# A change to a kernel

A Trainium2 kernel in raw Bass for eight cores. Each change is traced through the code before it is run; then its result is given, and at the end why.

## The inputs

From the reference program:

~~~python
D_MODEL = 2048
BATCH = 8
SEQ = 2048
DEPTH = 1
M_HEADS = 4
M_DH = 256
M_W = M_HEADS * M_DH
CONV_K = 4
CHUNK = 64
A_HEADS = 8
A_NOPE = 128
A_ROPE = 64
A_DV = 128
A_DQK = A_NOPE + A_ROPE
A_W = A_HEADS * A_DV
Q_LORA = 512
KV_LORA = 512
ROPE_THETA = 10000.0
Q_BLOCK = 128
N_MEM = 256
C_HEADS = 4
C_DH = 256
C_W = C_HEADS * C_DH
N_BRANCH = 3
EPS = 1e-6
IN_SPLITS = (2 * M_W, M_W, M_W, M_W, M_HEADS, M_HEADS,
             Q_LORA, KV_LORA, A_ROPE, A_W,
             C_W, C_W,
             N_BRANCH * D_MODEL)
IN_DIM = sum(IN_SPLITS)
kernel_name = "hybrid_mlstm_mla_memory_gated"
def setup_inputs(seed: int = 0) -> dict:
    key = jax.random.key(seed)
    ks = jax.random.split(key, 24)
    f32 = jnp.float32
    def nrm(k, shape, fan_in):
        return jax.random.normal(k, shape, f32) * (fan_in ** -0.5)
    def gain(k, shape):
        return 1.0 + 0.02 * jax.random.normal(k, shape, f32)
    x = jax.random.normal(ks[0], (BATCH, SEQ, D_MODEL), f32)
    mem = jax.random.normal(ks[1], (BATCH, N_MEM, D_MODEL), f32)
    start = jax.random.randint(ks[2], (BATCH, 1), 0, 4096, dtype=jnp.int32)
    positions = start + jnp.arange(SEQ, dtype=jnp.int32)[None, :]
    return {
        "x": x,
        "mem": mem,
        "positions": positions,
        "w_in": nrm(ks[3], (DEPTH, D_MODEL, IN_DIM), D_MODEL),
        "b_igate": 0.1 * jax.random.normal(ks[4], (DEPTH, M_HEADS), f32),
        "b_fgate": 3.0 + 3.0 * jax.random.uniform(ks[5], (DEPTH, M_HEADS), f32),
        "conv_w": nrm(ks[6], (DEPTH, CONV_K, 2 * M_W), CONV_K),
        "conv_b": 0.02 * jax.random.normal(ks[7], (DEPTH, 2 * M_W), f32),
        "mh_norm": gain(ks[8], (DEPTH, M_W)),
        "cq_norm": gain(ks[9], (DEPTH, Q_LORA)),
        "w_uq": nrm(ks[10], (DEPTH, Q_LORA, A_HEADS * A_DQK), Q_LORA),
        "ckv_norm": gain(ks[11], (DEPTH, KV_LORA)),
        "w_ukv": nrm(ks[12], (DEPTH, KV_LORA, A_HEADS * (A_NOPE + A_DV)), KV_LORA),
        "mem_norm": gain(ks[13], (DEPTH, D_MODEL)),
        "w_mem_kv": nrm(ks[14], (DEPTH, D_MODEL, 2 * C_W), D_MODEL),
        "w_br_m": nrm(ks[15], (DEPTH, M_W, D_MODEL), M_W),
        "w_br_a": nrm(ks[16], (DEPTH, A_W, D_MODEL), A_W),
        "w_br_c": nrm(ks[17], (DEPTH, C_W, D_MODEL), C_W),
        "w_out": nrm(ks[18], (DEPTH, D_MODEL, D_MODEL), D_MODEL),
        "norm": gain(ks[19], (DEPTH, D_MODEL)),
        "final_norm": gain(ks[20], (D_MODEL,)),
    }
~~~

## The kernel

This version passes the check below. Parts that the changes do not touch are left out, as marked.

~~~python
import math
import contextlib
import itertools
import numpy as np
import concourse.bass as bass
import concourse.mybir as mybir
from concourse.bass_utils import run_bass_kernel_spmd
F32 = mybir.dt.float32
BF16 = mybir.dt.bfloat16
I32 = mybir.dt.int32
AF = mybir.ActivationFunctionType
ALU = mybir.AluOpType
S = 2048
D = 2048
# ... lines 15 to 23 left out
MM = 0.2133
# ... lines 25 to 35 left out
class FW:
# ... lines 37 to 65 left out
    def wait_res(self, e, res):
        for k, v in res.w.items():
            self.wait(e, k, v)
# ... lines 69 to 101 left out
    def op(self, e, fn, reads=(), writes=(), accs=()):
# ... lines 103 to 107 left out
    def dma(self, q, out, in_, reads=(), writes=(), accs=()):
        self._deps(q, reads, writes, accs)
        d = self.dq[q]
        i = d["i"]
        d["i"] = (i + 1) % len(d["sems"])
        key = (q, i)
        if d["vals"][i]:
            self.wait(q, key, d["vals"][i])
        ins = self.eng[q].dma_start(out=out, in_=in_)
        d["vals"][i] += 16
        ins.then_inc(d["sems"][i], 16)
        self._mark(q, key, d["vals"][i], reads, writes, accs)
# ... lines 120 to 129 left out
        self.mem, self.h, self.a, self.b = mem, h, a, b
        self.rs = [Res(inherit) for _ in range(n)]
# ... lines 132 to 137 left out
    def alloc(self, name, shape, dt, n=1, top=False):
        sz = int(np.prod(shape[1:])) * (2 if dt == BF16 else 4)
        sz = (sz + 31) // 32 * 32
        fit = [i for i, (a, b) in enumerate(self.free) if b - a >= sz]
        assert fit, ("no room for", name, sz, self.free)
        i = fit[-1] if top else fit[0]
        a, b = self.free.pop(i)
        if top:
            t0 = b - sz
            rest = [(a, t0)]
        else:
            t0 = a
            rest = [(a + sz, b)]
        self.free[i:i] = [x for x in rest if x[1] > x[0]]
        inh = {}
        for (ta, tb, ev) in self.tomb:
            if ta < t0 + sz and t0 < tb:
                for k, v in ev.items():
                    inh[k] = max(inh.get(k, 0), v)
        self.n += 1
        h = self.nc.alloc_sbuf_tensor_at("%s_%d" % (name, self.n), list(shape), dt, offset=t0)
        return Tile(self, h, t0, t0 + sz, n, inh)
# ... lines 160 to 177 left out
class Ring:
    def __init__(self, items):
        self.items, self.i = list(items), 0
    def next(self):
        x = self.items[self.i % len(self.items)]
        self.i += 1
        return x
def build():
# ... lines 186 to 197 left out
    gf_d = din("g_final", [128, D])
# ... lines 199 to 219 left out
    KRT_d = dscr("KRT", [128, S])
# ... lines 221 to 223 left out
    QNT_d = dscr("QNT", [1024, S])
    QRT_d = dscr("QRT", [512, S])
    KNT_d = dscr("KNT", [1024, S])
    VA_d = dscr("VA", [8, 128, 16, 128])
    TRG_d = dscr("TRG", [3, 128, 512], F32)
    BH_d = dscr("BH", [16, 4, 128], F32)
    HMT_d = dscr("HMT", [2, 128, 4, 2048])
# ... lines 231 to 233 left out
    def dr(*key):
        if key not in dres:
            dres[key] = Res()
        return dres[key]
    with contextlib.ExitStack() as es:
        fw = FW(nc, es)
        mem = Mem(nc, 16512, 229344)
        banks = [(es.enter_context(nc.psum_tensor("bk%d" % i, [128, 512], F32)), Bank()) for i in range(8)]
        DB = Ring(banks[0:4])
        SB = banks[2:8]
        def b16(bk, k):
            return bk[:].bitcast(BF16).rearrange("p (k n) -> p k n", k=k)
        def mm(bk, r_bk, o, lhsT, rhs, start, stop, reads):
            fw.op("pe", lambda e: e.matmul(bk[o] if not isinstance(o, bass.AP) else o, lhsT=lhsT, rhs=rhs, start=start, stop=stop),
                  reads=reads, writes=[r_bk])
        def act(out, in_, func, reads, writes, accs=(), **kw):
            fw.op("act", lambda e: e.activation(out=out, in_=in_, func=func, **kw), reads=reads, writes=writes, accs=accs)
        def copy(eng, out, in_, reads, writes, accs=()):
            if eng == "act":
                fw.op("act", lambda e: e.copy(out=out, in_=in_), reads=reads, writes=writes, accs=accs)
            else:
                fw.op(eng, lambda e: e.tensor_copy(out=out, in_=in_), reads=reads, writes=writes, accs=accs)
        def tt(eng, out, in0, in1, op, reads, writes, accs=()):
            fw.op(eng, lambda e: e.tensor_tensor(out=out, in0=in0, in1=in1, op=op), reads=reads, writes=writes, accs=accs)
        def ts(eng, out, in0, s1, s2, op0, op1, reads, writes, accs=()):
            fw.op(eng, lambda e: e.tensor_scalar(out=out, in0=in0, scalar1=s1, scalar2=s2, op0=op0, op1=op1) if op1 is not None else
                  e.tensor_scalar(out=out, in0=in0, scalar1=s1, scalar2=None, op0=op0), reads=reads, writes=writes, accs=accs)
        def stt(out, in0, sc, in1, op0, op1, reads, writes, accs=()):
# ... lines 262 to 275 left out
        def evac_copy(out, in_, reads, writes, accs=()):
            alt[0] += 1
            copy("act" if alt[0] % 2 else "dve", out, in_, reads, writes, accs)
        def tiles(name, cnt, shape, dt, **kw):
            return [mem.alloc("%s%d" % (name, i), shape, dt, **kw) for i in range(cnt)]
        marks = set()
        RC = Res()
        identb = mem.alloc("identb", [128, 128], BF16)
        identf = mem.alloc("identf", [128, 128], F32)
        mneg = mem.alloc("mneg", [128, 128], BF16)
# ... lines 286 to 378 left out
        P = {}
        def p0_gen():
# ... lines 381 to 393 left out
            cur = {}
# ... lines 395 to 399 left out
            def step(x=None, c=None):
# ... lines 401 to 407 left out
                if c:
                    which, t_, bk, r_bk = c
# ... lines 410 to 582 left out
        def trig_spread():
            cosT = P["cos"] = mem.alloc("cosT", [128, S], F32, n=4)
            sinT = P["sin"] = mem.alloc("sinT", [128, S], F32, n=4)
            for dst, ks in ((cosT, COSK), (sinT, SINK)):
                for j in range(4):
                    fw.dma("sp", dst[32 * j:32 * j + 32, :].rearrange("p (g q) -> p g q", g=4), TRG_d[ks[j]].rearrange("(g f) q -> f g q", g=4),
                           reads=[dr("TRG", ks[j])], accs=dst.rs)
# ... lines 590 to 609 stand in the diff
                wb = w.sub(4 * (hh // 4), 4)
# ... lines 611 to 617 stand in the diff
                    P["p0_end"]()
                    P["sing"] = True
                    for _ in P["tg"]:
                        pass
# ... lines 622 to 628 stand in the diff
                o = ob.next()
                for u in range(4):
# ... lines 631 to 666 stand in the diff
            P["kmT"] = mem.alloc("kmT", [128, 8, 256], BF16)
            P["vm"] = mem.alloc("vm", [128, 2, 4, 260], BF16)
            fw.op("dve", lambda e: e.memset(P["vm"][:, :, :, 256:257], 2.0), writes=[P["vm"].r])
            P["e16"] = Ring(tiles("e16_", 6, [128, 516], BF16))
            P["e32"] = Ring(tiles("e32_", 2, [128, 512], F32))
# ... lines 672 to 716 left out
        def qk_block(h):
# ... lines 718 to 724 left out
            for ci in range(4):
# ... lines 726 to 729 left out
                nxt = P["pre"].next()
                fw.op("dve", lambda e: e.memset(nxt[:, 0:3], 0.0), writes=[nxt.r])
                for tb in range(4):
# ... lines 733 to 752 left out
                    nxt = box[0]
# ... lines 754 to 758 left out
        def v_block(jv):
            bif = P["bif"]
            w = w_get("v%d" % jv)
            for t_ in range(NT):
# ... lines 763 to 767 left out
                for u in range(2):
                    h = 2 * jv + u
                    def ev(bk, r_bk):
                        evac_copy(ov[:, u, 0:256], bk[:, 0:256], [r_bk], [], [o.r])
                        tt("dve", GIF[:, h:8:4, t_], bk[:, 256:258], bif[:, h:8:4], ALU.add, [r_bk, bif.r], [], accs=[r_gif])
                    yield from tm_unit(w, 258, lambda kc: htile(kc, t_), [rh[t_]], ev, c0=258 * u)
# ... lines 774 to 779 stand in the diff
            w = w_get("oz%d" % h)
            for t_ in range(NT):
                if t_ == 8:
                    yield from inner("oz%d" % h)
                def ev(bk, r_bk):
                    th, o = P["e32"].next(), P["e16"].next()
                    act(th[:], bk[:, 0:512], AF.Tanh, [r_bk], [th.r], scale=0.5)
                    stt(th[:, 256:512], th[:, 256:512], 1.0, bk[:, 256:512], ALU.add, ALU.mult, [th.r, r_bk], [th.r])
                    stt(th[:, 0:256], th[:, 0:256], 1.0, th[:, 256:512], ALU.add, ALU.mult, [th.r], [th.r])
                    tt("pool", o[:, 0:256], th[:, 0:256], gmh[:], ALU.mult, [th.r, gmh.r], [o.r])
                    fw.dma("sp", MG_d[t_ * 128:(t_ + 1) * 128, h * 256:(h + 1) * 256], o[:, 0:256], reads=[o.r], accs=[dr("MG", t_ // 2)])
# ... lines 791 to 797 stand in the diff
                gmh_load(h + 2)
            if h == 3:
                mem.release(*P["gmh"])
        def cq_block(blk):
            w = w_get("cq%d" % blk)
            for ci in range(4):
                row = (blk * 4 + ci) * 128
# ... lines 805 to 820 left out
        def mid_gen():
            for nm in [x for x in MIX + LAST if x[:2] != "me"]:
# ... lines 823 to 833 left out
                    yield from cq_block(j)
                else:
# ... lines 836 to 846 stand in the diff
                i = h % 2
                pr = h // 2
                for g in range(4):
                    src = pr * 128 + 64 * (g % 2) + 32 * i
                    fw.dma("sp", qrs[i][32 * g:32 * g + 32, :], QRT_d[src:src + 32, :], reads=[dr("QRT", pr)], writes=[qrs[i].r] if g == 0 else [], accs=[qrs[i].r] if g else [])
                fw.dma("sp", kns[i][:], KNT_d[h * 128:(h + 1) * 128, :], reads=[dr("KNT", h)], writes=[kns[i].r])
                fw.dma("sp", qns[i][:], QNT_d[h * 128:(h + 1) * 128, :], reads=[dr("QNT", h)], writes=[qns[i].r])
                fw.dma("sp", vxs[i][:], VA_d[h], reads=[dr("VA")], writes=[vxs[i].r])
# ... lines 855 to 867 stand in the diff
            rbs = Ring(tiles("rba", 1, [128, 512], F32, top=True))
            has = Ring(tiles("ha", 2, [128, 512], BF16, top=True))
            SBk, POk = Ring(SB[0:2] + SB[4:6]), Ring(SB[2:4])
            todo = []
            def later(n, f):
                todo.append([n, f])
            def tick():
                for x in list(todo):
                    x[0] -= 1
                    if x[0] <= 0:
                        todo.remove(x)
                        x[1]()
            def finish(h, qb, acc, po, r_po):
                dnk = []
                hi, lo, u, rb = his.next(), los.next(), us.next(), rbs.next()
                cols = slice(qb * 512, (qb + 1) * 512)
                az = azs[h % 2]
                def f1():
                    copy("dve", hi[:], acc[:], [acc.r], [hi.r])
                    tt("pool", lo[:], acc[:], hi[:], ALU.subtract, [acc.r, hi.r], [lo.r])
                    tt("dve", u[:], po[:, 0:512], az[:, cols], ALU.mult, [r_po, az.r], [u.r])
                def f2():
                    dnk.append(SBk.next())
                    dn, r_dn = dnk[0]
                    mm(dn, r_dn, (slice(None), slice(None)), twob[:], hi[:], True, False, [hi.r, RM])
                    mm(dn, r_dn, (slice(None), slice(None)), twob[:], lo[:], False, True, [lo.r, RM])
                def f3():
                    dn, r_dn = dnk[0]
                    act(rb[:], dn[:], AF.Ln, [r_dn], [rb.r])
                    act(rb[:], rb[:], AF.Exp, [rb.r], [rb.r], scale=-1.0)
                def f4():
                    o = has.next()
                    tt("dve", o[:], u[:], rb[:], ALU.mult, [u.r, rb.r], [o.r])
# ... lines 901 to 953 stand in the diff
                        loads_az(h + 1)
            while todo:
                tick()
                yield 0.3
            marks.add("HA0")
# ... lines 959 to 965 stand in the diff
            Bt, Gt, tmpg = [T(n, [128, 64], F32) for n in ("Bt", "Gt", "tmpg")]
            btT = T("btT", [64, 128], F32)
            misc = bub = bob = Ring(SB)
            GIv = GIF[:, 0:4, :].rearrange("p h t -> p (h t)")
            GFv = GIF[:, 4:8, :].rearrange("p h t -> p (h t)")
# ... lines 971 to 976 stand in the diff
            bk2, r_bk2 = misc.next()
# ... lines 978 to 984 stand in the diff
            fw.op("pe", lambda e: e.transpose(out=bk3[0:64, 0:128], in_=Bt[:], identity=identf[:]), reads=[Bt.r, RC], writes=[r_bk3])
            copy("act", btT[:], bk3[0:64, 0:128], [r_bk3], [btT.r])
# ... lines 987 to 992 stand in the diff
            hrs = tiles("hr", 2, [128, 4, 258], F32, top=True)
# ... lines 994 to 1012 left out
            def loads_g(c):
                if c < 16:
                    fw.dma("sp", g2s[c % 2][:], MG_d[c * 128:(c + 1) * 128, :], reads=[dr("MG", c // 2)], writes=[g2s[c % 2].r])
# ... lines 1016 to 1032 left out
            def P1s(c):
                i, o = (c // 2) % 2, slice((c % 2) * 128, (c % 2) * 128 + 128)
                q2, k2, DT, PT = q2s[i], k2s[i], DTs[c % 2], PTs[c % 2]
                bs, r_bs = misc.next()
# ... lines 1037 to 1061 left out
            def P2(c, hp):
                v2, qe, PT, Cb, hr, sc = v2s[c % 3], qes[c % 3], PTs[c % 2], Cbs[(c - 1) % 2], hrs[c % 2], scs[c % 2]
                for h in (2 * hp, 2 * hp + 1):
# ... lines 1065 to 1070 left out
                    act(hts[c % 2][:, h * 256:(h + 1) * 256], bo[:, 0:256], AF.Square, [r_bo], [hts[c % 2].r], [sc.r], scale=0.25 * 8192.0, accum_out=sc[:, h:h + 1])
            def P2n(c):
                hr, sc, ht, g2 = hrs[c % 2], scs[c % 2], hts[c % 2], g2s[c % 2]
                tt("pool", sc[:, 4:8], hr[:, :, 256:257].rearrange("p a b -> p (a b)"), hr[:, :, 256:257].rearrange("p a b -> p (a b)"), ALU.mult, [hr.r], [sc.r])
                ts("pool", sc[:, 4:8], sc[:, 4:8], 1.0, 16.0 * EPS * 2.0 ** 26, ALU.max, ALU.mult, [sc.r], [sc.r])
                tt("pool", sc[:, 4:8], sc[:, 4:8], sc[:, 0:4], ALU.add, [sc.r], [sc.r])
# ... lines 1077 to 1083 stand in the diff
                bt, r_bt = misc.next()
                btb = b16(bt, 8)
                for k in range(8):
                    fw.op("pe", lambda e: e.transpose(out=btb[:, k, :], in_=ht[:, k * 128:(k + 1) * 128], identity=identb[:]),
                          reads=[ht.r, RC], writes=[r_bt])
# ... lines 1089 to 1095 stand in the diff
                loads_b(c)
            loads_v(0)
# ... lines 1098 to 1100 left out
            loads_g(0)
# ... lines 1102 to 1111 left out
            for c in range(16):
# ... lines 1113 to 1115 left out
                yield 0.57
# ... lines 1117 to 1122 stand in the diff
                        yield 0.35
                    if h == 1:
# ... lines 1125 to 1148 left out
        def c_gen():
# ... lines 1150 to 1158 left out
            def loads(si):
                h, qb = steps[si]
# ... lines 1161 to 1166 left out
            def scores(si):
                h, qb = steps[si]
# ... lines 1169 to 1178 left out
            def turn(t):
# ... lines 1180 to 1184 left out
                if t < 8:
                    copy("act", hb2[:, t, :, :], btb, [r_bt], [], accs=[hb2.r])
                    return
                o = hos.next()
                copy("act", o[:], btb, [r_bt], [o.r])
                fw.dma("act", HCT_d[t // 8, :, t % 8, :], o[:].rearrange("p a b -> p (a b)"), reads=[o.r], accs=[dr("HCT", t // 8)])
            for si in range(4):
# ... lines 1192 to 1202 stand in the diff
            for si, (h, qb) in enumerate(steps):
                ps = nxt
                if si + 4 < 16:
                    loads(si + 4)
                if si + 1 < 16:
                    nxt = scores(si + 1)
# ... lines 1209 to 1239 left out
        def d_gen():
# ... lines 1241 to 1255 left out
            def bload():
                u = ld["b"]
                if u >= len(units):
                    return
                ld["b"] += 1
                th, c, b = units[u]
                t = wb[u % 4]
                fw.dma("pool", t[:].rearrange("p a b -> p (a b)"), wGB_d[c, b, :, 16:24, :].rearrange("p a b -> p (a b)"), writes=[t.r])
# ... lines 1264 to 1271 left out
            def gate_unit(u, ring):
# ... lines 1273 to 1275 left out
                for tb in range(2):
                    bk, r_bk = DB.next()
                    for kc in range(16):
                        mm(bk, r_bk, (slice(None), slice(None)), w[:, kc, :], hcol(kc, 2 * th + tb), kc == 0, kc == 15, [w.r] + rhg(2 * th + tb))
                        if kc % 8 == 7:
                            yield 8 * MM
                    sg = ring.next()
                    act(sg[:], bk[:], AF.Tanh, [r_bk], [sg.r], scale=0.5)
                    gates[u].append(sg)
# ... lines 1285 to 1292 stand in the diff
            hload(0, 1)
            for u in range(LA):
                for i, v in enumerate(gate_unit(u, sring)):
# ... lines 1296 to 1301 stand in the diff
            acc = tiles("acc", 2, [128, 512], F32)
            merged = [mem.alloc("mer0", [128, 16, 1024], BF16), None]
            wo, gfin = [None] * 4, None
            def wo_load(n4, t):
                wo[n4] = t
                fw.dma("pool", t[:].rearrange("p a b -> p (a b)"), wOUT_d[n4].rearrange("p a b -> p (a b)"), writes=[t.r])
            for u, (th, c, b) in enumerate(units):
# ... lines 1309 to 1327 left out
                for tb in range(2):
                    cols = slice(tb * 512, (tb + 1) * 512)
# ... lines 1330 to 1344 left out
                if th == 0 and c == 15:
                    hload(1, b)
                    while hq:
                        hq.pop(0)()
                if th == 1 and c == 15 and b < 2:
                    mem.release(hb[b])
                    wo_load(1 + b, mem.alloc("wo%d" % (1 + b), [128, 16, 512], BF16))
            for r in rh[8:16]:
                for dd in (r.w, r.r):
# ... lines 1354 to 1363 stand in the diff
            OB = Ring(banks)
            cur = {}
            def xload(t):
                if t < NT:
                    cur[t] = xts.next()
                    fw.dma("sp", cur[t][:], x_d[t * 128:(t + 1) * 128, :], writes=cur[t].rs)
# ... lines 1370 to 1390 left out
            def olast(t):
# ... lines 1392 to 1406 left out
                for n4 in range(4):
                    n = slice(n4 * 512, (n4 + 1) * 512)
                    if n4 % 2:
                        ts("dve", yt[:, n], yt[:, n], sto[:, c + 5:c + 6], None, ALU.mult, None, [yt.rs[n4], r_s], [yt.rs[n4]])
                    else:
                        act(yt[:, n], yt[:, n], AF.Copy, [yt.rs[n4], r_s], [yt.rs[n4]], scale=sto[:, c + 5:c + 6])
# ... lines 1413 to 1418 stand in the diff
                    yield 16 * MM
            for t in range(4):
                ofin(t)
            for t in range(4, NT - 1):
                for n4 in range(4):
                    ounit(t, n4)
                    yield 16 * MM
                ofin(t)
            yield from olast(NT - 1)
        def dense_all():
            yield from p0_gen()
# ... lines 1430 to 1436 stand in the diff
                if st["gen"] is None:
                    if st["i"] >= len(sides) or sides[st["i"]][1] not in marks:
                        return False
                    st["gen"], st["ratio"] = sides[st["i"]][0](), sides[st["i"]][2]
# ... lines 1441 to 1474 left out
def prep_shared(inp):
# ... lines 1476 to 1492 left out
    for pr in range(4):
        a, b = 2 * pr * 192, (2 * pr + 1) * 192
        cols = [a + ar(128), b + ar(128), a + 128 + x1, b + 128 + x1, a + 128 + x2, b + 128 + x2]
# ... lines 1496 to 1520 left out
        for ci in range(4):
# ... lines 1522 to 1538 left out
def kernel(**inputs):
# ... lines 1540 to 1546 left out
    res = run_bass_kernel_spmd(nc, in_maps, core_ids=list(range(8)))
    return np.stack([np.asarray(r["out"], np.float32) for r in res.results], axis=0)
~~~

## The check

Each version is built for the chip and then run in the instruction-level simulator with its race detector on. The run must end, and the outputs must be finite and agree with the reference within bounds. A version can fail by a data race, a semaphore race, a deadlock, NaN or inf, wrong values, a read of memory that it has not written, or a refusal by the build. The simulator fills memory that was never written with NaN and refuses most reads of bytes that still belong to an earlier tile. The race detector takes semaphore waits and drains, with what follows from them, as order. Queue order serves between TensorE's matmuls and transposes, except in the row-tile case below; on another engine it does not order a compute instruction's write after an earlier compute instruction's read, whatever the distance. It also counts as data races, when nothing orders them, two engines on one PSUM bank and 32-partition quadrant, reads included; two matmuls from different row tiles of one tiling mode into one bank and quadrant; and two Pool instructions in which different Q7 cores both read or both write the same 16 partitions, the cores being counted from each operand's start partition. A wait on an engine's compute instruction covers its earlier compute instructions. Most reads of SBUF or PSUM bytes last written under another tensor's name are refused, padding included.

## Change 1, to the kernel above

~~~diff
--- before.py
+++ after.py
@@ -590,20 +590,22 @@
         def p1_gen():
             DB.items = banks[:]
             cqnT, ckvnT = P["cqnT"], P["ckvnT"]
-            ob = Ring(tiles("ob", 6, [128, S], BF16))
-            def part(o, c, bk, r_bk, first):
-                evac_copy(o[:, c], bk[:, 0:512], [r_bk], [o.r] if first else [], [] if first else [o.r])
+            ob = Ring(tiles("ob", 6, [128, S], BF16, n=2))
+            def part(o, tb, bk, r_bk):
+                evac_copy(o[:, tb * 512:(tb + 1) * 512], bk[:, 0:512], [r_bk], *half(o, tb))
+            def half(o, tb):
+                return ([], [o.rs[tb // 2]]) if tb % 2 else ([o.rs[tb // 2]], [])
             def rotate(o, tb, bk, r_bk):
                 cols = slice(tb * 512, (tb + 1) * 512)
                 t1, t2 = t1s.next(), t1s.next()
                 tt("dve", t1[:], bk[:, 0:512], cosT[:, cols], ALU.mult, [r_bk, cosT.rs[tb]], [t1.r])
                 tt("dve", t2[0:64, :], bk[64:128, 0:512], sinT[64:128, cols], ALU.mult, [r_bk, sinT.rs[tb]], [t2.r])
                 tt("dve", t2[64:128, :], bk[0:64, 0:512], sinT[0:64, cols], ALU.mult, [r_bk, sinT.rs[tb]], [], [t2.r])
-                tt("pool", o[:, cols], t1[:], t2[:], ALU.add, [t1.r, t2.r], [o.r] if tb == 0 else [], [o.r] if tb else [])
+                tt("pool", o[:, cols], t1[:], t2[:], ALU.add, [t1.r, t2.r], *half(o, tb))
             def part_v(o, u, bk, r_bk):
                 ov = o[:].rearrange("p (h t c) -> p h t c", h=8, t=2)
                 evac_copy(ov[:, 4 * (u % 2):4 * (u % 2) + 4, u // 2, :], bk[:, 0:512].rearrange("p (h c) -> p h c", h=4), [r_bk],
-                          [o.r] if u == 0 else [], [o.r] if u else [])
+                          o.rs if u == 0 else [], o.rs if u else [])
             w = w_get("uk")
             for hh in range(8):
                 o = ob.next()
@@ -611,7 +613,7 @@
                 for tb in range(4):
                     cols = slice(tb * 512, (tb + 1) * 512)
                     yield from fm_unit(wb, (hh % 4) * 128, 128, lambda kc: ckvnT[:, kc, cols], [ckvnT.rs[tb]],
-                                       lambda bk, r_bk: part(o, cols, bk, r_bk, tb == 0), q=4)
+                                       lambda bk, r_bk: part(o, tb, bk, r_bk), q=4)
                     if hh == 0 and tb in (1, 3):
                         P["settle"]()
                 if hh == 1:
@@ -622,7 +624,7 @@
                     trig_spread()
                     cosT, sinT = P["cos"], P["sin"]
                     t1s = Ring(tiles("ro", 4, [128, 512], F32))
-                fw.dma("sp", KNT_d[hh * 128:(hh + 1) * 128, :], o[:], reads=[o.r], accs=[dr("KNT", hh)])
+                fw.dma("sp", KNT_d[hh * 128:(hh + 1) * 128, :], o[:], reads=o.rs, accs=[dr("KNT", hh)])
             w_done("uk")
             w = w_get("uv")
             for tp in range(NT // 2):
@@ -631,36 +633,35 @@
                     t_ = 2 * tp + u // 2
                     yield from tm_unit(w.sub(4 * (u % 2), 4), 512, lambda kc: ckvnT[:, kc, t_ * 128:(t_ + 1) * 128], [ckvnT.rs[t_ // 4]],
                                        lambda bk, r_bk: part_v(o, u, bk, r_bk), q=4)
-                fw.dma("sp", VA_d[:, :, 2 * tp:2 * tp + 2, :].rearrange("h p t c -> p h (t c)"), o[:].rearrange("p (h t) -> p h t", h=8), reads=[o.r], accs=[dr("VA")])
+                fw.dma("sp", VA_d[:, :, 2 * tp:2 * tp + 2, :].rearrange("h p t c -> p h (t c)"), o[:].rearrange("p (h t) -> p h t", h=8), reads=o.rs, accs=[dr("VA")])
             w_done("uv")
             mem.release(ckvnT)
             w = w_get("kr")
             kro = ob.next()
             for tb in range(4):
                 yield from fm_unit(w, 0, 128, lambda kc: hcol(kc, tb), rhg(tb), lambda bk, r_bk: rotate(kro, tb, bk, r_bk))
-            fw.dma("sp", KRT_d, kro[:], reads=[kro.r], accs=[dr("KRT")])
+            fw.dma("sp", KRT_d, kro[:], reads=kro.rs, accs=[dr("KRT")])
             w_done("kr")
-            marks.add("MLA0")
             w = w_get("uq")
             for pr in range(4):
                 wb = w.sub(4 * pr, 4)
                 o3 = [ob.next() for _ in range(3)]
                 for tb in range(4):
                     cols = slice(tb * 512, (tb + 1) * 512)
-                    for ci in (2, 0, 1):
+                    for ci in ((2, 0, 1) if pr or tb else (0, 1, 2)):
                         o = o3[ci]
                         def ev(bk, r_bk):
                             if ci == 2:
                                 rotate(o, tb, bk, r_bk)
                             else:
-                                copy("act", o[:, cols], bk[:, 0:512], [r_bk], [o.r] if tb == 0 else [], [o.r] if tb else [])
+                                copy("act", o[:, cols], bk[:, 0:512], [r_bk], *half(o, tb))
                         yield from fm_unit(wb, ci * 128, 128, lambda kc: cqnT[:, kc, cols], [cqnT.rs[tb]], ev, q=4)
-                for ci in range(2):
-                    hh = 2 * pr + ci
-                    fw.dma("sp", QNT_d[hh * 128:(hh + 1) * 128, :], o3[ci][:], reads=[o3[ci].r], accs=[dr("QNT", hh)])
-                fw.dma("sp", QRT_d[pr * 128:(pr + 1) * 128, :], o3[2][:], reads=[o3[2].r], accs=[dr("QRT", pr)])
-                if pr == 0:
-                    marks.add("UQ0")
+                    if tb % 2:
+                        c = slice(tb * 512 - 512, tb * 512 + 512)
+                        for ci in range(2):
+                            hh = 2 * pr + ci
+                            fw.dma("sp", QNT_d[hh * 128:(hh + 1) * 128, c], o3[ci][:, c], reads=[o3[ci].rs[tb // 2]], accs=[dr("QNT", hh)])
+                        fw.dma("sp", QRT_d[pr * 128:(pr + 1) * 128, c], o3[2][:, c], reads=[o3[2].rs[tb // 2]], accs=[dr("QRT", pr)])
             paced["on"] = True
             w_done("uq")
             mem.release(cosT, sinT, cqnT, *ob.items, *t1s.items)
@@ -774,6 +775,7 @@
                 fw.dma("sp", MV_d[t_ * 128:(t_ + 1) * 128, jv * 516:(jv + 1) * 516], o[:, 0:516], reads=[o.r], accs=[dr("MV", t_ // 2)])
             w_done("v%d" % jv)
             if jv == 1:
+                marks.add("V1")
                 mem.release(bif)
         def oz_block(h):
             gmh = P["gmh"][h % 2]
@@ -791,7 +793,7 @@
                 yield from tm_unit(w, 512, lambda kc: htile(kc, t_), [rh[t_]], ev)
                 if h == 3:
                     marks.add("MG%d" % t_)
-                    if t_ == 3:
+                    if t_ == 1:
                         marks.add("ML")
             w_done("oz%d" % h)
             if h < 2:
@@ -836,11 +838,12 @@
                     yield from {"qk": qk_block, "v": v_block, "oz": oz_block}[k](j)
         def mla_gen():
             SC = 1.0 / math.sqrt(192.0)
+            yield ("need", "MLA")
             kr = mem.alloc("kr", [128, S], BF16, top=True)
             qns = tiles("qn", 2, [128, S], BF16, top=True)
             qrs = tiles("qr", 2, [128, S], BF16, top=True)
             kns = tiles("kn", 2, [128, S], BF16, top=True)
-            vxs = tiles("vx", 1, [128, 16, 128], BF16, top=True)
+            vxs = tiles("vx", 2, [128, 16, 128], BF16, top=True)
             for lo, src in ((0, 0), (32, 64), (64, 32), (96, 96)):
                 fw.dma("sp", kr[lo:lo + 32, :], KRT_d[src:src + 32, :], reads=[dr("KRT")], accs=[kr.r])
             def loads_qk(h):
@@ -855,13 +858,10 @@
             def loads_az(h):
                 i = h % 2
                 fw.dma("sp", azs[i][:], AZT_d[h * 128:(h + 1) * 128, :], reads=[dr("AZT", h, tb) for tb in range(4)], writes=[azs[i].r])
-            yield ("need", "UQ0")
             loads_qk(0)
-            yield ("need", "MLA")
-            vxs += tiles("vxb", 1, [128, 16, 128], BF16, top=True)
             azs = tiles("az", 2, [128, S], BF16, top=True)
-            Ps = Ring(tiles("Pa", 4, [128, 512], BF16, top=True))
-            accs_ = Ring(tiles("den", 2, [128, 512], F32, top=True))
+            Ps = Ring(tiles("Pa", 8, [128, 512], BF16, top=True))
+            accs_ = Ring(tiles("den", 3, [128, 512], F32, top=True))
             us = Ring(tiles("ua", 2, [128, 512], F32, top=True))
             his = Ring(tiles("hia", 1, [128, 512], BF16, top=True))
             los = Ring(tiles("loa", 1, [128, 512], BF16, top=True))
@@ -901,53 +901,57 @@
                     fw.dma("sp", HAT_d[qb // 2, :, h, (qb % 2) * 512:(qb % 2) * 512 + 512], o[:], reads=[o.r], accs=[dr("HAT", qb // 2)])
                 later(1, f1)
                 later(4, f2)
-                later(5, f3)
+                later(4, f3)
                 later(7, f4)
             yield ("need", "AZT0")
             loads_az(0)
-            for h in range(8):
+            groups = [(h, qb, kq) for h in range(8) for qb in range(4) for kq in range(qb + 1)]
+            accd = {}
+            def emit_S(h, qb, kq):
                 i = h % 2
-                qn, qr, kn, vx = qns[i], qrs[i], kns[i], vxs[i]
-                for qb in range(4):
+                qn, qr, kn = qns[i], qrs[i], kns[i]
+                if kq == 0:
+                    accd[h, qb] = accs_.next()
+                acc = accd[h, qb]
+                its = []
+                for k in range(4 * kq, 4 * kq + 4):
+                    n = (4 * qb + 4 - max(k, 4 * qb)) * 128
+                    its.append((k, n, slice(4 * qb * 128 + 512 - n, 4 * qb * 128 + 512), slice(k * 128, (k + 1) * 128), SBk.next()))
+                for k, n, qc, kc_, (bs, r_bs) in its:
+                    mm(bs, r_bs, (slice(None), slice(0, n)), kn[:, kc_], qn[:, qc], True, False, [kn.r, qn.r])
+                for k, n, qc, kc_, (bs, r_bs) in its:
+                    hf = slice(64 * (k % 2), 64 * (k % 2) + 64)
+                    mm(bs, r_bs, (slice(None), slice(0, n)), kr[hf, kc_], qr[hf, qc], False, kq < qb, [kr.r, qr.r])
+                if kq == qb:
+                    for k, n, qc, kc_, (bs, r_bs) in its:
+                        mm(bs, r_bs, (slice(None), slice(0, 128)), identb[:], mneg[:], False, True, [RC, mneg.r])
+                res = []
+                for k, n, qc, kc_, (bs, r_bs) in its:
+                    p = Ps.next()
+                    act(p[:, 0:n], bs[:, 0:n], AF.Exp, [r_bs], [p.r], scale=SC)
+                    if k == 0:
+                        copy("dve", acc[:], p[:], [p.r], [acc.r])
+                    else:
+                        o = 512 - n
+                        tt("dve", acc[:, o:512], acc[:, o:512], p[:, 0:n], ALU.add, [acc.r, p.r], [acc.r])
+                    res.append((k, p, n))
+                return res
+            nxt = emit_S(*groups[0])
+            yield 7 * MM
+            for gi, (h, qb, kq) in enumerate(groups):
+                cur_ = nxt
+                if gi + 1 < len(groups):
+                    nxt = emit_S(*groups[gi + 1])
+                    yield 6 * MM
+                if kq == 0:
                     po, r_po = POk.next()
-                    acc = accs_.next()
-                    nkt = 4 * qb + 4
-                    def emit_S(kt):
-                        prs = []
-                        for j in range(2):
-                            k = kt + j
-                            n = (4 * qb + 4 - max(k, 4 * qb)) * 128
-                            prs.append((k, n, slice(4 * qb * 128 + 512 - n, 4 * qb * 128 + 512), slice(k * 128, (k + 1) * 128), SBk.next()))
-                        for k, n, qc, kc_, (bs, r_bs) in prs:
-                            mm(bs, r_bs, (slice(None), slice(0, n)), kn[:, kc_], qn[:, qc], True, False, [kn.r, qn.r])
-                        for j, (k, n, qc, kc_, (bs, r_bs)) in enumerate(prs):
-                            hf = slice(64 * j, 64 * j + 64)
-                            mm(bs, r_bs, (slice(None), slice(0, n)), kr[hf, kc_], qr[hf, qc], False, k < 4 * qb, [kr.r, qr.r])
-                        if kt >= 4 * qb:
-                            for k, n, qc, kc_, (bs, r_bs) in prs:
-                                mm(bs, r_bs, (slice(None), slice(0, 128)), identb[:], mneg[:], False, True, [RC, mneg.r])
-                        res = []
-                        for k, n, qc, kc_, (bs, r_bs) in prs:
-                            p = Ps.next()
-                            act(p[:, 0:n], bs[:, 0:n], AF.Exp, [r_bs], [p.r], scale=SC)
-                            if k == 0:
-                                copy("dve", acc[:], p[:], [p.r], [acc.r])
-                            else:
-                                o = 512 - n
-                                tt("dve", acc[:, o:512], acc[:, o:512], p[:, 0:n], ALU.add, [acc.r, p.r], [acc.r])
-                            res.append((p, n))
-                        return res
-                    q = emit_S(0)
+                vx = vxs[h % 2]
+                for k, p, n in cur_:
+                    mm(po, r_po, (slice(None), slice(512 - n, 512)), vx[:, k, :], p[:, 0:n], k == 0, k == 4 * qb + 3, [vx.r, p.r])
                     tick()
-                    yield 3 * MM
-                    for kt in range(nkt):
-                        if kt % 2 == 0 and kt + 2 < nkt:
-                            q += emit_S(kt + 2)
-                        p, n = q.pop(0)
-                        mm(po, r_po, (slice(None), slice(512 - n, 512)), vx[:, kt, :], p[:, 0:n], kt == 0, kt == nkt - 1, [vx.r, p.r])
-                        tick()
-                        yield 2.5 * MM * n / 512
-                    finish(h, qb, acc, po, r_po)
+                    yield MM * n / 512
+                if kq == qb:
+                    finish(h, qb, accd.pop((h, qb)), po, r_po)
                     if qb == 0 and h + 1 < 8:
                         yield ("need", "AZT%d" % (h + 1))
                         loads_qk(h + 1)
@@ -959,7 +963,6 @@
             marks.add("HA1")
             mem.release(kr, *qns, *qrs, *kns, *vxs, *azs, *Ps.items, *accs_.items, *us.items, *his.items, *los.items, *rbs.items, *has.items)
         def mlstm_gen():
-            yield ("need", "ML")
             T = lambda nm, s, d, **k: mem.alloc(nm, s, d, **k)
             At, WS = [T(n, [128, 64], F32) for n in ("At", "WS")]
             Mneg = T("Mneg", [128, 128], F32)
@@ -971,6 +974,7 @@
             ts("dve", Mneg[:], maskf[:], -1.0, 30000.0, ALU.add, ALU.mult, [maskf.r], [Mneg.r])
             act(tmpg[:], GFv, AF.Exp, [r_gif], [tmpg.r], scale=-1.0)
             act(tmpg[:], tmpg[:], AF.Ln, [tmpg.r], [tmpg.r], bias=1.0)
+            yield 1.5
             bk, r_bk = misc.next()
             mm(bk, r_bk, (slice(None), slice(0, 64)), maskf[:], tmpg[:], True, True, [tmpg.r, maskf.r])
             ts("dve", Bt[:], bk[:, 0:64], -1.0, None, ALU.mult, None, [r_bk], [Bt.r])
@@ -978,7 +982,7 @@
             mm(bk2, r_bk2, (slice(None), slice(0, 64)), onesf[:], tmpg[:], True, True, [tmpg.r, RM])
             ts("dve", Gt[:], bk2[:, 0:64], -1.0, None, ALU.mult, None, [r_bk2], [Gt.r])
             stt(At[:], GIv, -LN64, Bt[:], ALU.add, ALU.subtract, [r_gif, Bt.r], [At.r])
-            yield 1.0
+            yield 1.5
             tt("dve", tmpg[:], Gt[:], At[:], ALU.add, [Gt.r, At.r], [tmpg.r])
             act(WS[:], tmpg[:], AF.Exp, [tmpg.r], [WS.r])
             bk3, r_bk3 = misc.next()
@@ -987,6 +991,7 @@
             for h in range(4):
                 fw.dma("sp", BH_d[:, h, :], btT[h * 16:(h + 1) * 16, :], reads=[btT.r], accs=[dr("BH")])
             mem.release(Bt, Gt, tmpg, btT)
+            yield ("need", "ML")
             hm2 = tiles("hm", 1, [128, 8, 256], BF16, top=True)
             Cf = T("Cf", [128, 4, 2, 258], F32, n=4)
             Cbs = tiles("Cb", 2, [128, 4, 2, 258], BF16, n=4, top=True)
@@ -1077,7 +1082,6 @@
                 rsqrt(sc[:, 8:12], sc[:, 4:8], sc[:, 12:16], sc.r)
                 tt("pool", hr[:, :, 0:256], hr[:, :, 0:256], sc[:, 8:12].unsqueeze(2).to_broadcast([128, 4, 256]), ALU.mult, [sc.r, hr.r], [hr.r])
                 tt("pool", ht[:].rearrange("p (h c) -> p h c", h=4), hr[:, :, 0:256], g2[:].rearrange("p (h c) -> p h c", h=4), ALU.mult, [hr.r, g2.r], [ht.r])
-                loads_g(c + 2)
             def tail(c):
                 ht = hts[c % 2]
                 o = slice((c % 2) * 128, (c % 2) * 128 + 128)
@@ -1089,7 +1093,7 @@
                 copy("act", hm2[0][:, :, o], btb, [r_bt], [hm2[0].r])
                 if c % 2 == 1:
                     cp = c // 2
-                    fw.dma("sp", HMT_d[cp // 4, :, cp % 4, :], hm2[0][:].rearrange("p a b -> p (a b)"), reads=[hm2[0].r], accs=[dr("HMT", cp // 4)])
+                    fw.dma("act", HMT_d[cp // 4, :, cp % 4, :], hm2[0][:].rearrange("p a b -> p (a b)"), reads=[hm2[0].r], accs=[dr("HMT", cp // 4)])
             scs = stm.items
             loads(0)
             for c in range(3):
@@ -1117,6 +1121,8 @@
                 if c + 1 < 16:
                     P1s(c + 1)
                     yield 0.45
+                if c > 0:
+                    loads_g(c + 1)
                 for h in range(4):
                     if c < 15:
                         P1b(c, h)
@@ -1192,11 +1198,11 @@
                 loads(si)
             for b in range(4):
                 loads_z(b)
-            yield 4.0
+            yield 8.0
             P["mtail"]()
             hos = Ring(tiles("ho", 2, [128, 8, 128], BF16, top=True))
             Ps = Ring(tiles("Pc", 4, [128, 512], BF16, top=True))
-            yield 4.0
+            yield 1.0
             nxt = scores(0)
             yield 1.0
             turns = []
@@ -1285,8 +1291,6 @@
                 gload()
             sring = Ring(sgs)
             wb = [mem.alloc("wb%d" % i, [128, 8, 128], BF16) for i in range(4)]
-            for _ in range(4):
-                bload()
             yield ("need", "HM1")
             hb = [mem.alloc("hb0", [128, 4, 8, 256], BF16), mem.alloc("hb1", [128, 8, 1024], BF16), P["hb2"]]
             hload(0, 0)
@@ -1296,6 +1300,7 @@
                     if i % 2 == 0:
                         hq.pop(0)()
                     yield v
+                bload()
             yield ("need", "HC1")
             DB.items = banks[:]
             tmps = Ring(tiles("tm", 2, [128, 512], F32))
@@ -1354,10 +1359,9 @@
                     for k, v in dd.items():
                         hTs[1].r.r[k] = max(v, hTs[1].r.r.get(k, 0))
             mem.release(hTs[1])
-            wo_load(3, mem.alloc("wo3", [128, 16, 512], BF16))
+            wo3 = mem.alloc("wo3", [128, 16, 512], BF16)
             mem.release(hb[2], *wg, *wb, *sgs, *tmps.items, *acc)
             gfin = mem.alloc("gfin", [128, D], F32)
-            fw.dma("sp", gfin[:], gf_d, writes=[gfin.r])
             xts = Ring(tiles("xo", 6, [128, D], F32, n=4))
             jo = mem.alloc("jo", [128, D], BF16)
             sto = mem.alloc("sto", [128, 16 * 8], F32, n=16)
@@ -1413,6 +1417,11 @@
                     fw.dma("sp" if n4 % 2 else "act", out_d[t * 128:(t + 1) * 128, n], yt[:, n], reads=[yt.rs[n4]])
             for t in range(6):
                 xload(t)
+                if t == 3:
+                    fw.dma("sp", gfin[:], gf_d, writes=[gfin.r])
+            for r in cur[2].rs:
+                fw.wait_res("pool", r)
+            wo_load(3, wo3)
             for n4 in range(4):
                 for t in range(4):
                     ounit(t, n4)
@@ -1430,7 +1439,7 @@
             yield from p1_gen()
             yield from mid_gen()
             yield from d_gen()
-        sides = [(mla_gen, "MLA0", 0.38), (mlstm_gen, "ML", 0.34), (c_gen, "CZ0", 0.7)]
+        sides = [(mla_gen, "MLA", 0.345), (mlstm_gen, "V1", 0.34), (c_gen, "CZ0", 0.7)]
         st = {"gen": None, "i": 0, "d": 0.0, "s": 0.0, "ratio": 1.0, "need": None}
         def side_step():
             while True:
~~~

### Trace

1. Hunks in order.
   - `ob` gets `n=2`. `part`, `rotate`, `part_v` and the stores name `o.rs`, the first two through a new `half`.
   - `kr` drops mark `MLA0`. `uq` stores half rows after each odd `tb`, changes its first `ci` order, and drops `UQ0`.
   - New mark `V1` at the end of `v_block(1)`; `ML` moves from `t_ == 3` to `t_ == 1`.
   - `mla_gen` waits for `MLA` first. `vx` is 2 tiles at once, `Pa` 4→8, `den` 2→3; `f3` moves to delay 4.
   - The attention loop becomes groups of four key tiles with one group of lookahead.
   - `mlstm_gen` starts at `V1` and waits for `ML` after its prologue.
   - `loads_g(c + 2)` leaves `P2n`; `loads_g(c + 1)` enters the loop for `c > 0`. The HMT store goes to the `act` queue.
   - `c_gen` changes yields. `d_gen` moves `bload`, the `wo3` load and the `gfin` load.

2. Do all users of `ob` follow the two resources? `half(o, tb)` gives tb 0 → writes rs[0], tb 1 → accs rs[0], tb 2 → writes rs[1], tb 3 → accs rs[1]. Columns 0–1023 go with rs[0] and 1024–2047 with rs[1]. `part_v` spans both halves and names `o.rs` whole. The stores of KNT, VA and KRT read `o.rs`/`kro.rs`. No `o.r` on an `ob` tile remains in the printed `p1_gen`.

3. The half stores in `uq`: at tb = 1, `c` = 0:1024 with rs[0]; at tb = 3, `c` = 1024:2048 with rs[1]. They come after the `ci` loop, so all three tiles have been filled. For pr = 2 the ring returns to pr = 0's tiles, and the write at tb = 0 on rs[0] meets the store's read mark; rs[1] likewise at tb = 2. Both QNT stores are recorded as accs under one key, which `loads_qk` reads.

4. Marks: `MLA0` and `UQ0` lose their adders; does anything printed still ask for them? The sides list now says `"MLA"`, and the `UQ0` need is gone. `MLA` was already needed by the passing code, so it has an adder, in a left-out line. Heads beyond the first were loaded only after `MLA` before too, and the stores run in `p1_gen`, ahead of `mid_gen`.

5. Score banks. `SBk` is banks 2, 3, 6, 7; a group uses all four. Group 0 (0,0,0): k = 0..3, n = 512, 384, 256, 128, mask on all. The loop then emits group (0,1,0), whose `mm` writes wait for group 0's Exp reads through `r_bs`; those Exps are already emitted. On these banks PE waits for ACT, and ACT waits only for earlier PE work, so they close no cycle.
   - Row tiles: `hf` is 64·(k%2), each k in its own bank. When `f2` takes one bank, the rotation shifts and a bank meets the other parity. An Exp or Ln read lies between, and the new group opens with a full-height matmul that waits for it. No two different row tiles meet unordered in one bank.

6. `Pa` has 8. Group 0 takes 0–3, group 1 takes 4–7, and group 2 takes 0–3 in turn gi = 1, after the PV of group 0 was emitted in gi = 0. So the recorded read precedes the overwrite. With lookahead one, 8 is exactly enough.

7. Accumulators and PV. `accd[h, qb]` is made at kq = 0 and popped at kq = qb. Lookahead can make the next `acc` before `finish` reads the current; three slots leave room. `k == 0` starts `po` over 512 columns and `k == 4 * qb + 3` stops it. `po` alternates banks 4 and 5. The mask stop flag `kq < qb` equals the former `k < 4 * qb`.

8. `finish` timing: can `f3` run before `f2` fills `dnk`? Both reach zero in one tick; `list(todo)` keeps append order, so `f2` runs first. The tightest spacing is four ticks, `finish(h-1,3)` to `finish(h,0)`. The earlier one's f1 is at 1, f2/f3 at 4, f4 at 7; the later one's f1 is at 5, f2/f3 at 8. `hi`/`lo` single slots: read at 4, rewritten at 5. `rb`: read at 7, rewritten at 8. Both keep emission order.

9. Head change: after `finish(h,0)`, `loads_qk(h+1)` and `loads_az(h+1)` overwrite head h−1's slots. All S and PV of h−1 are emitted, and its last `f1`, which reads `az`, ran at the first tick of (h,0,0). The lookahead at that moment is (h,1,0), in head h's own slots. For (h+1,0,0) the loads precede by many groups.

10. mLSTM prologue reads `GIF`. `V1` is added after all sixteen `t_` of jv = 1; does it cover heads 0 and 1, written by `v_block(0)`? Accs on `r_gif` from jv = 0 must already be emitted; the order of `MIX` is left out, but v0 ahead of v1 is its evident order. `ML` at t_ = 1 covers MG rows 0–255, that is dr("MG", 0), which chunks 0 and 1 read.

11. `loads_g`: iteration 1 loads chunk 2, iteration 14 loads 15, iteration 15 gives 16, which `c < 16` rejects. Chunks 2..15 are covered once, as before. The slot is (c+1)%2, last read by `P2n(c-1)`. Where `P2n` is called is left out, as are the MG needs. The load for a chunk now comes later than its old place inside `P2n`, so an MG need that sufficed at the old place suffices now. An overwrite ahead of its reader would need `P2n(c-1)` to follow this point in iteration c; the printed lines do not show that.

12. The HMT store on `act` waits for the ACT copy into `hm2[0]` through its resource. The next copy waits for that DMA's read. HMT keeps its DRAM key. The DMA page of the Trainium skill says that ACT's queue may start ordinary DMAs, and order comes from the semaphore, which `dma` increments by 16.

13. `bload`: formerly four ahead, now one per gate unit over `range(LA)`. `wb` has four slots; LA = 4 gives the same state. LA is left out. Each unit pops `hq` twice, so LA = 4 would take eight closures, which suits four pieces for each of two `hload`s. Nothing printed contradicts it.

14. `wo3` is allocated before the releases, loaded later. `wait_res("pool", r)` uses marks of `xload(2)`, already emitted on SP. Those x loads wait on readers emitted earlier; none waits on wo3. So Pool waits on SP, PE waits on Pool, no cycle. `wo[3]` is set before the first `ounit(t, 3)`. `gfin` is loaded in the t = 3 trip, before `ofin`.

15. Space: `Pa` adds 4 KiB and `den` 2 KiB, but `mla_gen` now allocates after `MLA`, when cos, sin and `ob` are expected gone. The prologue tiles of `mlstm_gen` are small. No total can be formed.

16. Weighing: no printed line yields a certain fault. The riskiest access is the moved `loads_g(c + 1)` into the slot of `P2n(c-1)`; what is printed that closes it is the tracked `writes=[g2s[c % 2].r]`, given that `P2n(c-1)` is emitted first. LA comes second, space third. The forecast is a pass, with wrong values as the main alternative.

Verdict before the run: it passes the check (chance of passing: 77 in 100).

### Result

The version passed the check. It also gave the right result on a Trainium2 chip.

## Why change 1 passed

A near version produced NaN or inf:

~~~text
NonfiniteError: dt.float32@bk2_set:[[512, 128], [1, 512]]_acted has 12277 nan elements, 18.73321533203125%
~~~

From that version to this one (the hunks that bear on the fault; 24 others are left out):

~~~diff
--- before.py
+++ after.py
@@ -897,5 +902,5 @@
                 later(1, f1)
                 later(4, f2)
-                later(5, f3)
+                later(4, f3)
                 later(7, f4)
             yield ("need", "AZT0")
@@ -935,6 +940,6 @@
             yield 7 * MM
             for gi, (h, qb, kq) in enumerate(groups):
-                cur_ = nxt if gi == 0 else emit_S(*groups[gi])
-                if False and gi + 1 < len(groups):
+                cur_ = nxt
+                if gi + 1 < len(groups):
                     nxt = emit_S(*groups[gi + 1])
                     yield 6 * MM
~~~

The tightest place is the denominator bank. `f2` takes it from `SBk`, which holds banks 2, 3, 6, 7, and `f3` takes `Ln` of it. One `emit_S` now takes four banks, so any group emitted between `f2` and `f3` wraps onto that bank. `later(4, f2)` and `later(4, f3)` fire in one tick, and `list(todo)` keeps their order, so the `Ln` precedes the next group.

The near version had `later(5, f3)`. Groups (0,0,0) and (0,1,0) take eight slots, two rounds of the ring; at the fourth tick `f2` takes bk2. Group (0,1,1) then takes 3, 6, 7 and 2, so k = 7 writes scores over columns 0–127 of bk2, with `start` true. At the fifth tick `Ln` reads negative scores.

The message names bk2. Its 12277 NaNs fit within 128·128 = 16384 elements, about 75%: likely the masked half plus half the rest, though `mneg`'s contents are left out. Resource tracking orders these accesses, hence NaN and no race. Lookahead alone would not help: its next group also falls between ticks 4 and 5 (not run). The kernel before the change emitted two banks per `emit_S`, so delay 5 was safe there. The rule comes from the code.

The trace in hindsight. Steps 5 and 8 came closest: step 5 asserted that "An Exp or Ln read lies between", and step 8 put `f2` and `f3` in one tick. Neither counted that four `SBk.next()` calls return to `dn`'s bank, so the reason `f3` moved was not reached, and step 16 ranked `loads_g` first instead. Steps 4, 10, 11, 13 and 15 rested on left-out lines (the adder of `MLA`, `MIX`, the place of `P2n`, `LA`, the space total); the pass settles those doubts for the simulator, and the chip gave the right result too.

To carry over. When a change raises how many ring slots one emission takes, count the slots taken between each other user's write and its last read; here four from a ring of four leave no room for a bank held across a group.
